# A change to a kernel

A Trainium2 kernel in Tile. Each change is traced through the code before it is run; then its result is given, and at the end why.

## The inputs

From the reference program:

~~~python
D_MODEL = 1024
BATCH = 1
SEQ = 256
DEPTH = 4
N_MIXERS = 3
N_A = (DEPTH + 2) // 3
N_B = (DEPTH + 1) // 3
N_C = DEPTH // 3
CONV_KERNEL = 31
DA_HEADS = 8
DA_HEAD_DIM = 64
Q_BLOCK = 128
GMLP_FFN = 6 * D_MODEL
GMLP_HALF = GMLP_FFN // 2
GMLP_GROUPS = 4
CHUNK = 128
FFN_DIM = ((8 * D_MODEL // 3 + 127) // 128) * 128
FFN_CONV = 3
ALPHA = (2 * DEPTH) ** 0.25
BETA = (8 * DEPTH) ** -0.25
LN_EPS = 1e-5
RMS_EPS = 1e-5
kernel_name = "hybrid_conv_diffattn_gmlp_deepnorm"
_first_inputs = setup_inputs
_narrow_inputs = setup_inputs
~~~

The reference program's inputs, by name, type and shape:

~~~text
x: float32 [1, 256, 1024]
a_w_in: float32 [2, 1024, 2048]
a_b_in: float32 [2, 2048]
a_w_dw: float32 [2, 31, 1024]
a_b_dw: float32 [2, 1024]
a_ln_g: float32 [2, 1024]
a_ln_b: float32 [2, 1024]
a_w_out: float32 [2, 1024, 1024]
a_b_out: float32 [2, 1024]
b_w_qkv: float32 [1, 1024, 3072]
b_lq1: float32 [1, 64]
b_lk1: float32 [1, 64]
b_lq2: float32 [1, 64]
b_lk2: float32 [1, 64]
b_subln_g: float32 [1, 128]
b_w_o: float32 [1, 1024, 1024]
c_w_in: float32 [1, 1024, 6144]
c_b_in: float32 [1, 6144]
c_ln_g: float32 [1, 3072]
c_ln_b: float32 [1, 3072]
c_w_s: float32 [1, 4, 128, 128]
c_b_s: float32 [1, 4, 128]
c_w_out: float32 [1, 3072, 1024]
c_b_out: float32 [1, 1024]
f_w_up: float32 [4, 1024, 5632]
f_b_up: float32 [4, 5632]
f_w_dw: float32 [4, 3, 5632]
f_b_dw: float32 [4, 5632]
f_w_down: float32 [4, 2816, 1024]
f_b_down: float32 [4, 1024]
ln_mix_g: float32 [4, 1024]
ln_mix_b: float32 [4, 1024]
ln_ffn_g: float32 [4, 1024]
ln_ffn_b: float32 [4, 1024]
~~~

## The kernel

This version passes the check below. Lines that stand in the diff are not repeated here, as marked.

~~~python
import math
from contextlib import ExitStack
import concourse.bass as bass
import concourse.tile as tile
from concourse import mybir
from concourse.masks import make_identity
from concourse._compat import with_exitstack
F32 = mybir.dt.float32
F32R = mybir.dt.float32r
BF16 = mybir.dt.bfloat16
AF = mybir.ActivationFunctionType
ALU = mybir.AluOpType
AX = mybir.AxisListType
P = 128
D = 1024
T = 256
KT = D // P
DEPTH = 4
F = 2816
NPAIR = F // 256
KW = 31
PAD = KW - 1
HEADS = 8
# ... lines 24 to 30 stand in the diff
    pe, dve, act, pool = nc.tensor, nc.vector, nc.scalar, nc.gpsimd
    const = ctx.enter_context(tc.tile_pool(name="const", bufs=1))
    wpool = ctx.enter_context(tc.tile_pool(name="wpool", bufs=4))
    vecs = ctx.enter_context(tc.tile_pool(name="vecs", bufs=1))
    small = ctx.enter_context(tc.tile_pool(name="small", bufs=8))
    accp = ctx.enter_context(tc.tile_pool(name="accp", bufs=1, space=bass.MemoryType.PSUM))
    mmp = ctx.enter_context(tc.tile_pool(name="mmp", bufs=4, space=bass.MemoryType.PSUM))
    ident = const.tile([P, P], F32, name="ident")
    make_identity(nc, ident)
    neghalf = const.tile([P, 1], F32, name="neghalf")
    pool.memset(neghalf, -0.5)
    def bank():
        return mmp.tile([P, 512], F32, name="mm", tag="mm")
    def acc_bank(t, h):
# ... lines 45 to 50 stand in the diff
        return raw
# ... lines 52 to 59 stand in the diff
    def unit_cols(w, c0, n=256, k0=0, kn=KT):
        return halves(load(cols(w, c0, n, k0, kn), kn, n), kn, n)
    def unit_rows(w, k0):
        return halves(load(w[k0 * P:(k0 + 2) * P, :].rearrange("(k p) n -> p k n", p=P), 2, D), 2, D)
    def split(dst_h, dst_l, raw):
        act.activation(out=dst_h, in_=raw, func=AF.Identity)
        dve.tensor_tensor(out=dst_l, in0=raw, in1=dst_h.bitcast(F32), op=ALU.subtract)
    def mm3(ps, lh, ll, rh, rl, start, stop):
        pe.matmul(out=ps, lhsT=lh, rhs=rh, start=start, stop=False)
        pe.matmul(out=ps, lhsT=lh, rhs=rl, start=False, stop=False)
        pe.matmul(out=ps, lhsT=ll, rhs=rh, start=False, stop=stop)
    def bcast(vec, n, name, pool_=None, bufs=None):
# ... lines 72 to 84 stand in the diff
    def rstd_of(var, eps, scale=1.0):
        ve = small.tile([P, 1], F32, name="ve")
        dve.tensor_scalar(out=ve, in0=var, scalar1=scale, scalar2=eps, op0=ALU.mult, op1=ALU.add)
        rs = small.tile([P, 1], F32, name="rs")
        pool.tensor_tensor(out=rs, in0=ve, in1=neghalf, op=ALU.pow)
        return rs
    def stats_of(chunks):
        st = small.tile([P, len(chunks), 6], F32, name="bnst", tag=f"bnst{len(chunks)}")
        for c, ap in enumerate(chunks):
            dve.bn_stats(out=st[:, c, :], in_=ap)
        mv = small.tile([P, 2], F32, name="mv")
        dve.bn_aggr(out=mv, in_=st)
        return mv, rstd_of(mv[:, 1:2], EPS)
    xa = [const.tile([P, D], F32, name=f"xa{t}") for t in range(2)]
# ... lines 99 to 127 stand in the diff
            s = slice(h * 512, (h + 1) * 512)
            dve.tensor_tensor(out=x[:, s], in0=acc[t][h], in1=x[:, s], op=ALU.add)
        mv, rs = stats_of([x[:, :512], x[:, 512:]])
# ... lines 131 to 149 stand in the diff
            for h in range(2):
# ... lines 151 to 169 stand in the diff
                hp = p.tile([P, T + 2], F32, name="hp", tag="hp", bufs=4)
                pool.memset(hp[:, 0:2], 0.0)
                act.activation(out=hp[:, 2:], in_=ps[:, :T], func=AF.Identity, bias=b_up[:, c:c + 1])
                act.activation(out=yy, in_=ps[:, :T].rearrange("p (t n) -> p t n", t=2), func=AF.Identity, scale=w2[:, c:c + 1], bias=cb[:, c:c + 1])
                for d, w_ in ((1, w1), (0, w0)):
                    dve.scalar_tensor_tensor(out=yy, in0=hp[:, d:d + T].rearrange("p (t n) -> p t n", t=2), scalar=w_[:, c:c + 1], in1=yy, op0=ALU.mult, op1=ALU.add)
            def up(pr):
                y = [p.tile([P, 2, 2, P], F32, name=f"y{s}", tag=f"y{s}") for s in range(2)]
                if pr == 0:
                    raws = [load(cols(wu, s * F), KT, 256) for s in range(2)]
                    bks = [[bank() for n in range(2)] for s in range(2)]
# ... lines 181 to 298 stand in the diff
                lk = bcast(ins["b_lk" + n][j], 64, "lk" + n, p, 1)
                dve.tensor_tensor(out=lq, in0=lq, in1=lk, op=ALU.mult)
                e = p.tile([P, 1], F32, name="le" + n, tag="le" + n, bufs=1)
                dve.reduce_sum(out=e, in_=lq, axis=AX.X)
                act.activation(out=e, in_=e, func=AF.Exp)
                es.append(e)
            nlam = p.tile([P, 1], F32, name="nlam", tag="nlam", bufs=1)
            dve.tensor_tensor(out=nlam, in0=es[0], in1=es[1], op=ALU.subtract)
            dve.tensor_scalar(out=nlam, in0=nlam, scalar1=lam_init, scalar2=-1.0, op0=ALU.add, op1=ALU.mult)
# ... lines 308 to 323 stand in the diff
            oh = p.tile([P, 2, HEADS, P], F32R, name="oh", tag="oh", bufs=1)
            ol = p.tile([P, 2, HEADS, P], F32R, name="ol", tag="ol", bufs=1)
            cnt = [0]
# ... lines 327 to 355 stand in the diff
                mx = small.tile([P, 2], F32, name="mx")
                dve.reduce_max(out=mx, in_=sv, axis=AX.X)
                dve.tensor_scalar(out=mx, in0=mx, scalar1=-0.125, scalar2=None, op0=ALU.mult)
                sm = small.tile([P, 2], F32, name="sm")
                for c in range(2):
                    act.activation(out=s[:, c, 0:nk], in_=s[:, c, 0:nk], func=AF.Exp, scale=0.125, bias=mx[:, c:c + 1], accum_out=sm[:, c:c + 1])
                rc = small.tile([P, 2], F32, name="rc")
                dve.reciprocal(out=rc, in_=sm)
                dve.tensor_tensor(out=rc[:, 1:2], in0=rc[:, 1:2], in1=nlam, op=ALU.mult)
# ... lines 365 to 377 stand in the diff
                sq = p.tile([P, P], F32, name="sq", tag="sq")
                ss = small.tile([P, 1], F32, name="ss")
# ... lines 380 to 460 stand in the diff
                    for t in range(2):
                        pe.matmul(out=sv[:, (2 * t + n) * P:(2 * t + n + 1) * P], lhsT=v[t][:, c * P:(c + 1) * P], rhs=wsT[:, c // 6, :], start=True, stop=True)
                gi = pr // 3
                sb = p.tile([P, 4, P], F32, name="sb", tag="sb", bufs=1)
                dve.tensor_tensor(out=sb, in0=sv.rearrange("p (m t) -> p m t", t=P), in1=bs[:, gi:gi + 1, :].broadcast_to([P, 4, P]), op=ALU.add)
# ... lines 466 to 508 stand in the diff
        "f_w_up", "f_b_up", "f_w_dw", "f_b_dw", "f_w_down", "f_b_down",
        "ln_mix_g", "ln_mix_b", "ln_ffn_g", "ln_ffn_b"]
def kernel(**inputs):
    import numpy as _np
    import concourse.bacc as _bacc
    from concourse.bass_utils import run_bass_kernel_spmd as _run
    nc = _bacc.Bacc("TRN2", target_bir_lowering=False, num_devices=1)
    arrays, aps = {}, {}
    for name in _INS:
        a = _np.ascontiguousarray(inputs[name])
        arrays[f"in_{name}_dram"] = a
# ... lines 520 to 525 stand in the diff
~~~

## The check

Each version is built for the chip and then run in the instruction-level simulator with its race detector on. The run must end, and the outputs must be finite and agree with the reference within bounds. A version can fail by a data race, a semaphore race, a deadlock, NaN or inf, wrong values, a read of memory that it has not written, or a refusal by the build. The simulator fills memory that was never written with NaN and refuses most reads of bytes that still belong to an earlier tile. Tile gives a tile its slot at its first write; tiles of one tag take their slots in the order in which the code first writes them, while other ready work may be reordered; a deadlock over slots is found when the kernel is built.

## Change 1, to the kernel above

~~~diff
--- before.py
+++ after.py
@@ -24,7 +24,8 @@
 HALF = 3072
 ALPHA = (2 * DEPTH) ** 0.25
 EPS = 1e-5
-PE_TAPS = 8
+PE_TAPS = 10
+PE_TAPS_LAST = (10, 18)
 @with_exitstack
 def trunk(ctx: ExitStack, tc: tile.TileContext, ins, out):
     nc = tc.nc
@@ -45,6 +46,7 @@
         return accp.tile([P, 512], F32, name=f"acc{t}{h}", tag=f"acc{t}{h}")
     def accs():
         return [[acc_bank(t, h) for h in range(2)] for t in range(2)]
+    order = {}
     def load(src, a, b):
         raw = wpool.tile([P, a, b], F32, name="raw", tag="raw")
         nc.sync.dma_start(out=raw, in_=src)
@@ -52,8 +54,11 @@
     def halves(raw, a, b):
         hi = wpool.tile([P, a, b], F32R, name="whi", tag="whi")
         lo = wpool.tile([P, a, b], F32R, name="wlo", tag="wlo")
-        act.activation(out=hi, in_=raw, func=AF.Identity)
-        dve.tensor_tensor(out=lo, in0=raw, in1=hi.bitcast(F32), op=ALU.subtract)
+        with ExitStack() as st:
+            for ins_ in order.values():
+                st.enter_context(tc.issue_after(ins_))
+            act.activation(out=hi, in_=raw, func=AF.Identity)
+            dve.tensor_tensor(out=lo, in0=raw, in1=hi.bitcast(F32), op=ALU.subtract)
         return hi, lo
     def cols(w, c0, n=256, k0=0, kn=KT):
         return w[k0 * P:(k0 + kn) * P, c0:c0 + n].rearrange("(k p) n -> p k n", p=P)
@@ -72,13 +77,17 @@
         t = (pool_ or vecs).tile([P, n], F32, name=name, tag=name, bufs=bufs)
         nc.sync.dma_start(out=t, in_=vec.rearrange("(o n) -> o n", o=1).broadcast_to([P, n]))
         return t
-    def rows_to_cols(dst, srcs):
+    def load_rows(srcs):
+        tiles = []
+        for src in srcs:
+            t = vecs.tile([P, P], F32, name="prow", tag="prow", bufs=6)
+            nc.sync.dma_start(out=t[:src.shape[0], :], in_=src)
+            tiles.append((t, src.shape[0]))
+        return tiles
+    def to_cols(dst, tiles):
         n0 = 0
         ps = bank()
-        for src in srcs:
-            r = src.shape[0]
-            t = vecs.tile([P, P], F32, name="prow", tag="prow", bufs=2)
-            nc.sync.dma_start(out=t[:r, :], in_=src)
+        for t, r in tiles:
             pe.transpose(out=ps[:, n0:n0 + r], in_=t[:r, :], identity=ident[:r, :r])
             n0 += r
         dve.tensor_copy(dst[:, :n0], ps[:, :n0])
@@ -99,29 +108,25 @@
     xT = const.tile([P, 2, KT, P], F32, name="xT")
     xT_h = const.tile([P, 2, KT, P], F32R, name="xT_h")
     xT_l = const.tile([P, 2, KT, P], F32R, name="xT_l")
-    def to_channels(t, raw):
-        pss = []
+    def to_channels(t, lv):
         for q in range(2):
-            ps = bank()
+            ps = bank() if t == 0 else acc_bank(0, q)
             psv = ps.rearrange("p (k n) -> p k n", k=4)
             for k in range(4):
                 pe.transpose(out=psv[:, k, :], in_=xa[t][:, (4 * q + k) * P:(4 * q + k + 1) * P], identity=ident)
             sl = (slice(None), t, slice(4 * q, 4 * q + 4))
-            if raw:
-                if q:
-                    act.activation(out=xT[sl], in_=psv, func=AF.Identity)
-                else:
-                    dve.tensor_copy(xT[sl], psv)
-            pss.append((xT[sl] if raw else psv, xT_h[sl], xT_l[sl]))
-        return pss
-    def split_channels(pss):
-        for src, h, l in pss:
-            split(h, l, src)
-    def residual(t, nb):
-        if nb is None:
+            if q:
+                order["act"] = act.activation(out=xT[sl], in_=psv, func=AF.Identity).ins
+            else:
+                order["dve"] = dve.tensor_copy(xT[sl], psv).ins
+        if lv["halves"]:
+            for q in range(2):
+                sl = (slice(None), t, slice(4 * q, 4 * q + 4))
+                split(xT_h[sl], xT_l[sl], xT[sl])
+        if lv["nb"] is None:
             dve.tensor_scalar(out=xa[t], in0=xa[t], scalar1=ALPHA, scalar2=None, op0=ALU.mult)
         else:
-            dve.scalar_tensor_tensor(out=xa[t], in0=xa[t], scalar=ALPHA, in1=nb, op0=ALU.mult, op1=ALU.add)
+            dve.scalar_tensor_tensor(out=xa[t], in0=xa[t], scalar=ALPHA, in1=lv["nb"], op0=ALU.mult, op1=ALU.add)
     def layer_norm(t, acc, lv):
         x = xa[t]
         for h in range(2):
@@ -131,19 +136,38 @@
         for h in range(2):
             s = slice(h * 512, (h + 1) * 512)
             dve.scalar_tensor_tensor(out=x[:, s], in0=x[:, s], scalar=mv[:, 0:1], in1=lv["g"][:, s], op0=ALU.subtract, op1=ALU.mult)
-            dve.scalar_tensor_tensor(out=x[:, s], in0=x[:, s], scalar=rs, in1=lv["b"][:, s], op0=ALU.mult, op1=ALU.add)
+        for h in range(2):
+            s = slice(h * 512, (h + 1) * 512)
+            order["dve"] = dve.scalar_tensor_tensor(out=x[:, s], in0=x[:, s], scalar=rs, in1=lv["b"][:, s], op0=ALU.mult, op1=ALU.add).ins
             if lv["last"]:
                 nc.sync.dma_start(out=out[0, t * P:(t + 1) * P, s], in_=x[:, s])
-        if not lv["last"]:
-            pss = to_channels(t, lv["raw"])
-            split_channels(pss)
-            residual(t, lv["nb"])
-    def col_mm(ps, wt_, n, t, x, k, start, stop):
-        pe.matmul(out=ps[:, t * P:(t + 1) * P], lhsT=wt_[:, k, n * P:(n + 1) * P], rhs=x[:, t, k, :], start=start, stop=stop)
-    def proj_cols(ps, wh, wl, n):
+    def finish(acc, lv, steps):
+        for s in steps[0]:
+            s()
+        layer_norm(0, acc, lv)
+        for n, s in enumerate(steps[1]):
+            if n == 3 and not lv["last"]:
+                to_channels(0, lv)
+            s()
+        if len(steps[1]) < 4 and not lv["last"]:
+            to_channels(0, lv)
+        layer_norm(1, acc, lv)
+        return lambda: to_channels(1, lv)
+    def proj_cols(ps, ws, n):
+        wh, wl = ws
         for k in range(KT):
             mm3(ps[:, :T], wh[:, k, n * P:(n + 1) * P], wl[:, k, n * P:(n + 1) * P],
                 xT_h[:, :, k, :], xT_l[:, :, k, :], k == 0, k == KT - 1)
+    def proj_cols_f32(ps, w, n, t):
+        for k in range(KT):
+            pe.matmul(out=ps[:, t * P:(t + 1) * P], lhsT=w[:, k, n * P:(n + 1) * P], rhs=xT[:, t, k, :], start=k == 0, stop=k == KT - 1)
+    def proj_tokens(ps, ws, t):
+        for k in range(KT):
+            wh, wl = ws[k // 4]
+            mm3(ps, xT_h[:, t, k, :], xT_l[:, t, k, :], wh[:, k % 4, :], wl[:, k % 4, :], k == 0, k == KT - 1)
+    def proj_tokens_f32(ps, ws, t):
+        for k in range(KT):
+            pe.matmul(out=ps, lhsT=xT[:, t, k, :], rhs=ws[k // 4][:, k % 4, :], start=k == 0, stop=k == KT - 1)
     def proj_rows(acc, t, hh, hl, ws, kl, k0, nk):
         wh, wl = ws
         for k in range(2):
@@ -151,19 +175,21 @@
                 hs = slice(h * 512, (h + 1) * 512)
                 mm3(acc[t][h], hh[:, t, kl + k, :], hl[:, t, kl + k, :], wh[:, k, hs], wl[:, k, hs], k0 + k == 0, k0 + k == nk - 1)
     def ffn_params(i):
-        prm = vecs.tile([P, 264], F32, name="prm", tag="prm", bufs=2)
         bu = ins["f_b_up"][i].rearrange("(r c) -> r c", c=P)
         bd = ins["f_b_dw"][i].rearrange("(r c) -> r c", c=P)
         wd = ins["f_w_dw"][i].rearrange("k (r c) -> k r c", c=P)
-        rows_to_cols(prm, [bu, bd, wd[0], wd[1], wd[2]])
-        cb = prm[:, 220:264]
-        dve.tensor_tensor(out=cb, in0=prm[:, 176:220], in1=prm[:, 0:44], op=ALU.mult)
-        dve.tensor_tensor(out=cb, in0=cb, in1=prm[:, 44:88], op=ALU.add)
-        return [prm[:, 44 * k:44 * (k + 1)] for k in range(6)]
-    def ffn(i, prm, lv):
+        rows = load_rows([bu, bd, wd[0], wd[1], wd[2]])
+        def turned():
+            prm = vecs.tile([P, 264], F32, name="prm", tag="prm", bufs=2)
+            to_cols(prm, rows)
+            cb = prm[:, 220:264]
+            dve.tensor_tensor(out=cb, in0=prm[:, 176:220], in1=prm[:, 0:44], op=ALU.mult)
+            dve.tensor_tensor(out=cb, in0=cb, in1=prm[:, 44:88], op=ALU.add)
+            return [prm[:, 44 * k:44 * (k + 1)] for k in range(6)]
+        return turned
+    def ffn(i, prm, lv, turn, nxt):
         with tc.tile_pool(name=f"ffn{i}", bufs=2) as p:
             b_up, _, w0, w1, w2, cb = prm
-            acc = accs()
             wu, wdn = ins["f_w_up"][i], ins["f_w_down"][i]
             pend = []
             def taps(ps, c, yy):
@@ -181,118 +207,182 @@
                     for t in range(2):
                         for s in range(2):
                             for n in range(2):
-                                for k in range(KT):
-                                    col_mm(bks[s][n], raws[s], n, t, xT, k, k == 0, k == KT - 1)
+                                proj_cols_f32(bks[s][n], raws[s], n, t)
+                        if t == 0:
+                            turn()
                     for s in range(2):
                         for n in range(2):
                             taps(bks[s][n], s * 22 + n, y[s][:, :, n, :])
                 else:
                     for s in range(2):
-                        hi, lo = unit_cols(wu, s * F + pr * 256)
+                        ws = unit_cols(wu, s * F + pr * 256)
                         for n in range(2):
                             ps = bank()
-                            proj_cols(ps, hi, lo, n)
+                            proj_cols(ps, ws, n)
                             taps(ps, s * 22 + pr * 2 + n, y[s][:, :, n, :])
                 act.activation(out=y[0], in_=y[0], func=AF.Silu)
                 dve.tensor_tensor(out=y[0], in0=y[0], in1=y[1], op=ALU.mult)
-                hh = p.tile([P, 2, 2, P], F32R, name="hh", tag="hh", bufs=4)
-                hl = p.tile([P, 2, 2, P], F32R, name="hl", tag="hl", bufs=4)
+                hh = p.tile([P, 2, 2, P], F32R, name="hh", tag="hh", bufs=5)
+                hl = p.tile([P, 2, 2, P], F32R, name="hl", tag="hl", bufs=5)
                 split(hh, hl, y[0])
                 pend.append((pr, hh, hl))
-            def down(items):
-                ws = [unit_rows(wdn, 2 * pr) for pr, _, _ in items]
-                for t in range(2):
-                    for (pr, hh, hl), w in zip(items, ws):
-                        proj_rows(acc, t, hh, hl, w, 0, 2 * pr, 22)
-                    if items[-1][0] == NPAIR - 1:
-                        layer_norm(t, acc, lv)
+            def down(pr, hh, hl, w, t):
+                proj_rows(acc, t, hh, hl, w, 0, 2 * pr, 22)
             for pr in range(NPAIR):
                 up(pr)
-                if pr >= 2 and pr < NPAIR - 1:
-                    down([pend.pop(0)])
-            down(pend)
-    def proj_out(hh, hl, w, lv):
-        acc = accs()
-        ws = [unit_rows(w, 2 * q) for q in range(4)]
-        for t in range(2):
-            for q in range(4):
-                proj_rows(acc, t, hh, hl, ws[q], 2 * q, 2 * q, KT)
-            layer_norm(t, acc, lv)
+                if pr == 0:
+                    acc = accs()
+                if pr == 3 and nxt:
+                    nxt = nxt()
+                if pr == 6 and nxt:
+                    nxt = nxt()
+                if pr >= 3 and pr < NPAIR - 1:
+                    it = pend.pop(0)
+                    w = unit_rows(wdn, 2 * it[0])
+                    for t in range(2):
+                        down(*it, w, t)
+            its = [(*it, unit_rows(wdn, 2 * it[0])) for it in pend]
+            return finish(acc, lv, [[lambda it=it, t=t: down(*it, t) for it in its] for t in range(2)]), nxt
     def conv_params(j):
-        prm = vecs.tile([P, 40 + KW * 8], F32, name="cprm", tag="cprm", bufs=1)
         rws = [ins["a_b_in"][j].rearrange("(r c) -> r c", c=P)] + \
               [ins[n][j].rearrange("(r c) -> r c", c=P) for n in ("a_b_dw", "a_ln_g", "a_ln_b")]
         wrow = ins["a_w_dw"][j].rearrange("k (r c) -> (k r) c", c=P)
-        rows_to_cols(prm, rws + [wrow[0:124], wrow[124:248]])
-        return prm
-    def conv(j, prm, lv):
+        rows = load_rows(rws + [wrow[0:124], wrow[124:248]])
+        def turned():
+            prm = vecs.tile([P, 40 + KW * 8], F32, name="cprm", tag="cprm")
+            to_cols(prm, rows)
+            return prm
+        return turned
+    def conv_weights(j, pr):
+        return [load(cols(ins["a_w_in"][j], s * D + pr * 256), KT, 256) for s in (1, 0)]
+    def conv(j, prm, lv, turn, nxt, w_first):
         with tc.tile_pool(name=f"conv{j}", bufs=2) as p:
-            b_in, b_dw, lg, lb, wt = prm[:, 0:16], prm[:, 16:24], prm[:, 24:32], prm[:, 32:40], prm[:, 40:]
             hp = p.tile([P, KT, PAD + T], F32, name="chp", tag="chp", bufs=1)
             pool.memset(hp[:, :, 0:PAD], 0.0)
             cv = p.tile([P, KT, T], F32, name="cv", tag="cv", bufs=1)
-            win = ins["a_w_in"][j]
-            def tap(c, k):
-                return hp[:, c, k:k + T], wt[:, k * 8 + c:k * 8 + c + 1]
-            for pr in range(4):
-                wa, wg = load(cols(win, pr * 256), KT, 256), load(cols(win, D + pr * 256), KT, 256)
-                bks = [[bank() for s in range(2)] for n in range(2)]
+            wout = ins["a_w_out"][j]
+            def project(pr, ws=None):
+                ws = ws or conv_weights(j, pr)
+                bks = [[acc_bank(n, s) if pr == 1 else bank() for s in range(2)] for n in range(2)]
                 for t in range(2):
-                    for n in range(2):
-                        for s, w_ in ((1, wg), (0, wa)):
-                            for k in range(KT):
-                                col_mm(bks[n][s], w_, n, t, xT, k, k == 0, k == KT - 1)
+                    for n, s in ((0, 0), (1, 0), (0, 1), (1, 1)) if pr == 0 and t == 0 else ((0, 0), (0, 1), (1, 0), (1, 1)):
+                        proj_cols_f32(bks[n][s], ws[s], n, t)
+                    if pr == 0 and t == 0:
+                        turn()
+                return bks
+            b0 = project(0, w_first)
+            if callable(prm):
+                prm = prm()
+            b_in, b_dw, lg, lb, wt = prm[:, 0:16], prm[:, 16:24], prm[:, 24:32], prm[:, 32:40], prm[:, 40:]
+            def glu(pr, bks):
                 for n in range(2):
                     c = 2 * pr + n
                     sg = p.tile([P, T], F32, name="sg", tag="sg")
-                    act.activation(out=sg, in_=bks[n][1][:, :T], func=AF.Sigmoid, bias=b_in[:, 8 + c:9 + c])
-                    dve.scalar_tensor_tensor(out=hp[:, c, PAD:], in0=bks[n][0][:, :T], scalar=b_in[:, c:c + 1], in1=sg, op0=ALU.add, op1=ALU.mult)
-                for k in range(PE_TAPS, KW):
+                    act.activation(out=sg, in_=bks[n][0][:, :T], func=AF.Sigmoid, bias=b_in[:, 8 + c:9 + c])
+                    dve.scalar_tensor_tensor(out=hp[:, c, PAD:], in0=bks[n][1][:, :T], scalar=b_in[:, c:c + 1], in1=sg, op0=ALU.add, op1=ALU.mult)
+            def w_tap(c, k):
+                return wt[:, k * 8 + c:k * 8 + c + 1]
+            def dve_taps(pr, k0, k1, t0=0, t1=T, first=PE_TAPS):
+                for k in range(k0, k1):
                     for c in (2 * pr, 2 * pr + 1):
-                        y = cv[:, c, :]
-                        x_, w_ = tap(c, k)
-                        if k == PE_TAPS:
-                            dve.tensor_scalar(out=y, in0=x_, scalar1=w_, scalar2=b_dw[:, c:c + 1], op0=ALU.mult, op1=ALU.add)
+                        y, x_ = cv[:, c, t0:t1], hp[:, c, k + t0:k + t1]
+                        if k == first:
+                            dve.tensor_scalar(out=y, in0=x_, scalar1=w_tap(c, k), scalar2=b_dw[:, c:c + 1], op0=ALU.mult, op1=ALU.add)
                         else:
-                            dve.scalar_tensor_tensor(out=y, in0=x_, scalar=w_, in1=y, op0=ALU.mult, op1=ALU.add)
-            tm = [[acc_bank(t, h) for h in range(2)] for t in range(2)]
+                            dve.scalar_tensor_tensor(out=y, in0=x_, scalar=w_tap(c, k), in1=y, op0=ALU.mult, op1=ALU.add)
             def region(c, t):
                 return tm[t][c // 4][:, (c % 4) * P:(c % 4 + 1) * P]
-            for c in range(KT):
-                for k in range(PE_TAPS):
-                    dg = p.tile([P, P], F32, name="dg", tag="dg", bufs=16)
-                    act.activation(out=dg, in_=ident, func=AF.Identity, scale=wt[:, k * 8 + c:k * 8 + c + 1])
-                    for t in range(2):
-                        pe.matmul(out=region(c, t), lhsT=hp[:, c, k + t * P:k + (t + 1) * P], rhs=dg, start=c % 4 == 0 and k == 0, stop=False)
-            for c in range(KT):
+            def pe_taps(pr, k0, k1, ts=(0, 1)):
+                for k in range(k0, k1):
+                    for c in (2 * pr, 2 * pr + 1):
+                        dg = p.tile([P, P], F32, name="dg", tag="dg", bufs=12)
+                        act.activation(out=dg, in_=ident, func=AF.Identity, scale=w_tap(c, k))
+                        for t in ts:
+                            pe.matmul(out=region(c, t), lhsT=hp[:, c, k + t * P:k + (t + 1) * P], rhs=dg, start=c % 4 == 0 and k == 0, stop=False)
+            def add_rest(pr, t):
+                for c in (2 * pr, 2 * pr + 1):
+                    pe.matmul(out=region(c, t), lhsT=cv[:, c, t * P:(t + 1) * P], rhs=ident, start=False, stop=c % 4 == 3)
+            n0, n1 = PE_TAPS_LAST
+            KM = (PE_TAPS + KW) // 2
+            glu(0, b0)
+            dve_taps(0, PE_TAPS, KM)
+            b1 = project(1)
+            glu(1, b1)
+            dve_taps(0, KM, KW)
+            tm = accs()
+            dve_taps(1, PE_TAPS, KM)
+            b2 = project(2)
+            nxt = nxt()
+            glu(2, b2)
+            dve_taps(1, KM, KW)
+            pe_taps(0, 0, PE_TAPS)
+            pe_taps(1, 0, PE_TAPS)
+            b3 = project(3)
+            dve_taps(2, PE_TAPS, KM)
+            glu(3, b3)
+            nxt = nxt()
+            ws = [unit_rows(wout, 0)]
+            dve_taps(2, KM, KW)
+            pe_taps(2, 0, PE_TAPS)
+            pe_taps(3, 0, n0)
+            ws.append(unit_rows(wout, 2))
+            for pr in range(3):
                 for t in range(2):
-                    pe.matmul(out=region(c, t), lhsT=cv[:, c, t * P:(t + 1) * P], rhs=ident, start=False, stop=c % 4 == 3)
+                    add_rest(pr, t)
+            dve_taps(3, n0, KW, 0, P, n0)
+            add_rest(3, 0)
             z = [p.tile([P, D], F32, name=f"z{t}", tag=f"z{t}", bufs=1) for t in range(2)]
-            sw = p.tile([P, 2, KT, P], F32, name="sw", tag="sw", bufs=1)
             hh = p.tile([P, 2, KT, P], F32R, name="chh", tag="chh", bufs=1)
             hl = p.tile([P, 2, KT, P], F32R, name="chl", tag="chl", bufs=1)
             def normalise(t):
                 mv, rs = stats_of([tm[t][0], tm[t][1]])
                 for h in range(2):
-                    dve.tensor_scalar(out=z[t][:, h * 512:(h + 1) * 512], in0=tm[t][h], scalar1=mv[:, 0:1], scalar2=rs, op0=ALU.subtract, op1=ALU.mult)
+                    order["dve"] = dve.tensor_scalar(out=z[t][:, h * 512:(h + 1) * 512], in0=tm[t][h], scalar1=mv[:, 0:1], scalar2=rs, op0=ALU.subtract, op1=ALU.mult).ins
+            def activate(t):
                 for q in range(2):
                     ps = bank()
                     for n in range(4):
                         pe.transpose(out=ps[:, n * P:(n + 1) * P], in_=z[t][:, (4 * q + n) * P:(4 * q + n + 1) * P], identity=ident)
+                    sw = p.tile([P, 4, P], F32, name="sw", tag="sw")
                     for n in range(4):
                         c = 4 * q + n
-                        act.activation(out=sw[:, t, c, :], in_=ps[:, n * P:(n + 1) * P], func=AF.Silu, scale=lg[:, c:c + 1], bias=lb[:, c:c + 1])
+                        act.activation(out=sw[:, n, :], in_=ps[:, n * P:(n + 1) * P], func=AF.Silu, scale=lg[:, c:c + 1], bias=lb[:, c:c + 1])
                     sl = (slice(None), t, slice(4 * q, 4 * q + 4))
-                    split(hh[sl], hl[sl], sw[sl])
-            for t in range(2):
-                normalise(t)
-            proj_out(hh, hl, ins["a_w_out"][j], lv)
-    def attention(li, j, lv):
+                    split(hh[sl], hl[sl], sw)
+            normalise(0)
+            pe_taps(3, n0, n1, (1,))
+            dve_taps(3, n1, KW, P, T, n1)
+            activate(0)
+            add_rest(3, 1)
+            normalise(1)
+            ws += [unit_rows(wout, 4), unit_rows(wout, 6)]
+            acc = accs()
+            def step(t, q):
+                proj_rows(acc, t, hh, hl, ws[q], 2 * q, 2 * q, KT)
+                if t == 0 and q == 1:
+                    activate(1)
+            return finish(acc, lv, [[lambda t=t, q=q: step(t, q) for q in range(4)] for t in range(2)]), nxt
+    def attention_params(li, j):
+        rows = load_rows([ins["b_subln_g"][j:j + 1, :]])
+        lam_init = 0.8 - 0.6 * math.exp(-0.3 * li)
+        def turned():
+            sub = vecs.tile([P, 8], F32, name="sub")
+            to_cols(sub, rows)
+            dve.tensor_scalar(out=sub[:, 1:2], in0=sub[:, 0:1], scalar1=1.0 - lam_init, scalar2=None, op0=ALU.mult)
+            return sub
+        return turned
+    def attention(li, j, sub, lv, turn, nxt):
         lam_init = 0.8 - 0.6 * math.exp(-0.3 * li)
         with tc.tile_pool(name=f"attn{j}", bufs=2) as p:
-            sub = p.tile([P, 8], F32, name="sub", tag="sub", bufs=1)
-            rows_to_cols(sub, [ins["b_subln_g"][j:j + 1, :]])
-            dve.tensor_scalar(out=sub[:, 1:2], in0=sub[:, 0:1], scalar1=1.0 - lam_init, scalar2=None, op0=ALU.mult)
+            w = ins["b_w_qkv"][j]
+            v = p.tile([P, 2, D], F32, name="v", tag="v", bufs=1)
+            raws = [load(cols(w, 2 * D, 512, 4 * kk, 4), 4, 512) for kk in range(2)]
+            for t in range(2):
+                ps = bank()
+                proj_tokens_f32(ps, raws, t)
+                if t == 0:
+                    turn()
+                act.activation(out=v[:, t, 0:512], in_=ps, func=AF.Identity)
             es = []
             for n in ("1", "2"):
                 lq = bcast(ins["b_lq" + n][j], 64, "lq" + n, p, 1)
@@ -308,16 +398,11 @@
             mask = p.tile([P, 2 * P], F32, name="mask", tag="mask", bufs=1)
             pool.memset(mask, 0.0)
             pool.affine_select(out=mask[:, P:], in_=mask[:, P:], pattern=[[-1, P]], compare_op=ALU.is_ge, fill=-1e30, base=0, channel_multiplier=1)
-            w = ins["b_w_qkv"][j]
-            v = p.tile([P, 2, D], F32, name="v", tag="v", bufs=1)
-            ws = [[unit_cols(w, 2 * D + c * 512, 512, 4 * kk, 4) for kk in range(2)] for c in range(2)]
+            ws = [unit_cols(w, 2 * D + 512, 512, 4 * kk, 4) for kk in range(2)]
             for t in range(2):
-                for c in range(2):
-                    vp = bank()
-                    for kt in range(KT):
-                        wh, wl = ws[c][kt // 4]
-                        mm3(vp, xT_h[:, t, kt, :], xT_l[:, t, kt, :], wh[:, kt % 4, :], wl[:, kt % 4, :], kt == 0, kt == KT - 1)
-                    act.activation(out=v[:, t, c * 512:(c + 1) * 512], in_=vp, func=AF.Identity)
+                ps = bank()
+                proj_tokens(ps, ws, t)
+                act.activation(out=v[:, t, 512:], in_=ps, func=AF.Identity)
             qz = [p.tile([P, 2, T], F32, name=f"qz{n}", tag=f"qz{n}", bufs=1) for n in range(4)]
             for q in qz:
                 pool.memset(q, 0.0)
@@ -327,29 +412,29 @@
             def abank():
                 cnt[0] += 1
                 return acc_bank(cnt[0] % 4 // 2, cnt[0] % 2)
-            def project(hp_):
+            def projections(hp_):
                 wq = unit_cols(w, hp_ * 256)
                 wk = unit_cols(w, D + hp_ * 256)
-                res = []
-                for n in range(2):
+                res = [[None, None], [None, None]]
+                def q_step(n):
                     ps = bank()
-                    proj_cols(ps, *wq, n)
-                    q_ = qz[(2 * hp_ + n) % 4]
+                    proj_cols(ps, wq, n)
+                    q_ = res[n][0] = qz[(2 * hp_ + n) % 4]
                     for c in range(2):
                         act.activation(out=q_[c * 64:(c + 1) * 64, c, :], in_=ps[c * 64:(c + 1) * 64, :T], func=AF.Identity)
+                def k_step(n):
                     ps = bank()
-                    proj_cols(ps, *wk, n)
-                    k_ = p.tile([P, T], F32, name="kT", tag="kT", bufs=4)
+                    proj_cols(ps, wk, n)
+                    k_ = res[n][1] = p.tile([P, T], F32, name="kT", tag="kT", bufs=4)
                     act.activation(out=k_, in_=ps[:, :T], func=AF.Identity)
-                    res.append((q_, k_))
-                return res
+                return res, [lambda: q_step(0), lambda: k_step(0), lambda: q_step(1), lambda: k_step(1)]
             def weights(qT, kT, t):
                 nk = (t + 1) * P
                 ps = abank()
                 psv = ps.rearrange("p (c n) -> p c n", c=2)[:, :, 0:nk]
                 for c in range(2):
                     pe.matmul(out=psv[:, c, :], lhsT=qT[:, c, t * P:(t + 1) * P], rhs=kT[:, 0:nk], start=True, stop=True)
-                s = p.tile([P, 2, T], F32, name="s", tag="s", bufs=3)
+                s = p.tile([P, 2, T], F32, name="s", tag="s", bufs=4)
                 sv = s[:, :, 0:nk]
                 mk = mask[:, 2 * P - nk:].unsqueeze(1).broadcast_to([P, 2, nk])
                 dve.tensor_tensor(out=sv, in0=psv, in1=mk, op=ALU.add)
@@ -365,13 +450,15 @@
                 dve.tensor_scalar(out=s[:, 0, 0:nk], in0=s[:, 0, 0:nk], scalar1=rc[:, 0:1], scalar2=None, op0=ALU.mult)
                 dve.scalar_tensor_tensor(out=s[:, 0, 0:nk], in0=s[:, 1, 0:nk], scalar=rc[:, 1:2], in1=s[:, 0, 0:nk], op0=ALU.mult, op1=ALU.add)
                 return s
-            def values(h, s, t, on):
+            def turn_weights(s, t):
                 nk = (t + 1) * P
                 pa = abank()
                 for kb in range(t + 1):
                     pe.transpose(out=pa[:, kb * P:(kb + 1) * P], in_=s[:, 0, kb * P:(kb + 1) * P], identity=ident)
-                aT = p.tile([P, T], F32, name="aT", tag="aT")
+                aT = p.tile([P, T], F32, name="aT", tag="aT", bufs=4)
                 dve.tensor_copy(aT[:, 0:nk], pa[:, 0:nk])
+                return aT
+            def values(h, aT, t, on):
                 po = abank()
                 for kb in range(t + 1):
                     pe.matmul(out=po[:, 0:P], lhsT=aT[:, kb * P:(kb + 1) * P], rhs=v[:, kb, h * P:(h + 1) * P], start=kb == 0, stop=kb == t)
@@ -380,81 +467,115 @@
                 act.activation(out=sq, in_=po[:, 0:P], func=AF.Square, accum_out=ss)
                 rs = rstd_of(ss, EPS, 1.0 / P)
                 act.activation(out=on[:, t, :], in_=po[:, 0:P], func=AF.Identity, scale=rs)
-            def heads(hp_, qk):
+            def turn_head(h, on):
+                ps = abank()
+                for t in range(2):
+                    pe.transpose(out=ps[:, t * P:(t + 1) * P], in_=on[:, t, :], identity=ident)
+                pst = ps[:, :T].rearrange("p (t n) -> p t n", t=2)
+                act.activation(out=oh[:, :, h, :], in_=pst, func=AF.Identity, scale=sub[:, 1:2])
+                dve.scalar_tensor_tensor(out=ol[:, :, h, :], in0=pst, scalar=sub[:, 1:2], in1=oh[:, :, h, :].bitcast(F32), op0=ALU.mult, op1=ALU.subtract)
+            def run(pair, pieces, before):
+                hp_, qk = pair
                 sw = [[weights(qk[n][0], qk[n][1], t) for t in range(2)] for n in range(2)]
+                pieces[0]()
+                before()
+                pieces[1]()
+                aT = [[turn_weights(sw[n][t], t) for t in range(2)] for n in range(2)]
+                pieces[2]()
+                on = [p.tile([P, 2, P], F32, name="on", tag="on", bufs=3) for n in range(2)]
                 for n in range(2):
-                    h = 2 * hp_ + n
-                    on = p.tile([P, 2, P], F32, name="on", tag="on")
                     for t in range(2):
-                        values(h, sw[n][t], t, on)
-                    ps = abank()
-                    for t in range(2):
-                        pe.transpose(out=ps[:, t * P:(t + 1) * P], in_=on[:, t, :], identity=ident)
-                    pst = ps[:, :T].rearrange("p (t n) -> p t n", t=2)
-                    act.activation(out=oh[:, :, h, :], in_=pst, func=AF.Identity, scale=sub[:, 1:2])
-                    dve.scalar_tensor_tensor(out=ol[:, :, h, :], in0=pst, scalar=sub[:, 1:2], in1=oh[:, :, h, :].bitcast(F32), op0=ALU.mult, op1=ALU.subtract)
-            qk = project(0)
-            for hp_ in range(4):
-                nxt = project(hp_ + 1) if hp_ < 3 else None
-                heads(hp_, qk)
-                qk = nxt
-            proj_out(oh, ol, ins["b_w_o"][j], lv)
-    def gmlp(j, lv):
-        with tc.tile_pool(name=f"gmlp{j}", bufs=2) as p:
-            bu = p.tile([P, 24], F32, name="gbu", tag="gbu", bufs=1)
-            rows_to_cols(bu, [ins["c_b_in"][j][0:HALF].rearrange("(r c) -> r c", c=P)])
-            wsT = p.tile([P, 4, P], F32, name="wsT", tag="wsT", bufs=1)
-            rows_to_cols(wsT.rearrange("p g t -> p (g t)"), [ins["c_w_s"][j, gi] for gi in range(4)])
+                        values(2 * hp_ + n, aT[n][t], t, on[n])
+                pieces[3]()
+                def end():
+                    for n in range(2):
+                        turn_head(2 * hp_ + n, on[n])
+                return end
+            qk, st = projections(0)
+            for s in st:
+                s()
+            prm = nxt()
+            end = lambda: None
+            for hp_ in range(3):
+                nqk, st = projections(hp_ + 1)
+                end = run((hp_, qk), st, end)
+                qk = nqk
+            prm = prm()
+            wo = [unit_rows(ins["b_w_o"][j], 2 * q) for q in range(4)]
+            abank = bank
+            acc = accs()
+            def step(t, q):
+                proj_rows(acc, t, oh, ol, wo[q], 2 * q, 2 * q, KT)
+            end = run((3, qk), [lambda: step(0, 0), lambda: step(0, 1), lambda: step(0, 2), lambda: None], end)
+            return finish(acc, lv, [[lambda: step(1, 0), end, lambda: step(0, 3)], [lambda q=q: step(1, q) for q in (1, 2, 3)]]), prm
+    def gmlp_params(j):
+        rows_b = load_rows([ins["c_b_in"][j][0:HALF].rearrange("(r c) -> r c", c=P)])
+        rows_w = load_rows([ins["c_w_s"][j, gi] for gi in range(4)])
+        bs = vecs.tile([P, 4, P], F32, name="bs")
+        nc.sync.dma_start(out=bs, in_=ins["c_b_s"][j].rearrange("(o g) t -> o g t", o=1).broadcast_to([P, 4, P]))
+        def turned():
+            bu = vecs.tile([P, 24], F32, name="gbu")
+            to_cols(bu, rows_b)
+            wsT = vecs.tile([P, 4, P], F32, name="wsT")
+            to_cols(wsT.rearrange("p g t -> p (g t)"), rows_w)
             for gi in range(4):
                 pool.affine_select(out=wsT[:, gi, :], in_=wsT[:, gi, :], pattern=[[1, P]], compare_op=ALU.is_ge, fill=0.0, base=0, channel_multiplier=-1)
-            bs = p.tile([P, 4, P], F32, name="bs", tag="bs", bufs=1)
-            nc.sync.dma_start(out=bs, in_=ins["c_b_s"][j].rearrange("(o g) t -> o g t", o=1).broadcast_to([P, 4, P]))
+            return bu, wsT, bs
+        return turned
+    def gmlp(j, prm, lv, turn, nxt):
+        bu, wsT, bs = prm
+        with tc.tile_pool(name=f"gmlp{j}", bufs=2) as p:
             w = ins["c_w_in"][j]
             v = [p.tile([P, HALF], F32, name=f"gv{t}", tag=f"gv{t}", bufs=1) for t in range(2)]
             st = [p.tile([P, 6, 6], F32, name=f"gst{t}", tag=f"gst{t}", bufs=1) for t in range(2)]
-            def v_chunks(cl):
-                ws, bv = {}, {}
-                for c in cl:
-                    bv[c] = bcast(ins["c_b_in"][j][HALF + c * 512:HALF + (c + 1) * 512], 512, "gbv", p, 2)
-                    ws[c] = [unit_cols(w, HALF + c * 512, 512, 4 * kk, 4) for kk in range(2)]
+            def v_chunk(c):
+                cs = slice(c * 512, (c + 1) * 512)
+                src = [cols(w, HALF + c * 512, 512, 4 * kk, 4) for kk in range(2)]
+                ws = [load(s, 4, 512) if c == 0 else halves(load(s, 4, 512), 4, 512) for s in src]
+                bv = bcast(ins["c_b_in"][j][HALF + c * 512:HALF + (c + 1) * 512], 512, "gvec", p, 3)
                 for t in range(2):
-                    for c in cl:
-                        cs = slice(c * 512, (c + 1) * 512)
-                        vp = bank()
-                        for kt in range(KT):
-                            wh, wl = ws[c][kt // 4]
-                            mm3(vp, xT_h[:, t, kt, :], xT_l[:, t, kt, :], wh[:, kt % 4, :], wl[:, kt % 4, :], kt == 0, kt == KT - 1)
-                        dve.tensor_tensor(out=v[t][:, cs], in0=vp, in1=bv[c], op=ALU.add)
-                        act.activation(out=v[t][:, cs], in_=v[t][:, cs], func=AF.Gelu)
-                        dve.bn_stats(out=st[t][:, c, :], in_=v[t][:, cs])
-            v_chunks([0, 1])
-            for c in range(2, 6):
-                v_chunks([c])
+                    vp = bank()
+                    if c == 0:
+                        proj_tokens_f32(vp, ws, t)
+                        if t == 0:
+                            turn()
+                    else:
+                        proj_tokens(vp, ws, t)
+                    dve.tensor_tensor(out=v[t][:, cs], in0=vp, in1=bv, op=ALU.add)
+                    act.activation(out=v[t][:, cs], in_=v[t][:, cs], func=AF.Gelu)
+                    dve.bn_stats(out=st[t][:, c, :], in_=v[t][:, cs])
+            v_chunk(0)
+            for c in range(1, 6):
+                v_chunk(c)
+            pend = []
+            us = {}
+            def project(pr):
+                ws = unit_cols(w, pr * 256)
+                u = us[pr] = p.tile([P, 2, 2, P], F32, name="u", tag="u", bufs=3)
+                for n in range(2):
+                    c = 2 * pr + n
+                    ps = bank()
+                    proj_cols(ps, ws, n)
+                    act.activation(out=u[:, :, n, :], in_=ps[:, :T].rearrange("p (t n) -> p t n", t=2), func=AF.Gelu, bias=bu[:, c:c + 1])
+            project(0)
             mvs = []
             for t in range(2):
                 mv = small.tile([P, 2], F32, name="mv")
                 dve.bn_aggr(out=mv, in_=st[t])
                 mvs.append((mv, rstd_of(mv[:, 1:2], EPS)))
-            for c in range(6):
+            def normalise(c):
                 cs = slice(c * 512, (c + 1) * 512)
-                gv = bcast(ins["c_ln_g"][j][cs], 512, "glg", p, 1)
-                bv = bcast(ins["c_ln_b"][j][cs], 512, "glb", p, 1)
+                gv = bcast(ins["c_ln_g"][j][cs], 512, "gvec", p, 3)
+                bv = bcast(ins["c_ln_b"][j][cs], 512, "gvec", p, 3)
                 for t in range(2):
                     mv, rs = mvs[t]
                     dve.scalar_tensor_tensor(out=v[t][:, cs], in0=v[t][:, cs], scalar=mv[:, 0:1], in1=gv, op0=ALU.subtract, op1=ALU.mult)
                     dve.scalar_tensor_tensor(out=v[t][:, cs], in0=v[t][:, cs], scalar=rs, in1=bv, op0=ALU.mult, op1=ALU.add)
             acc = accs()
-            pend = []
             def gate(pr):
-                hi, lo = unit_cols(w, pr * 256)
-                u = p.tile([P, 2, 2, P], F32, name="u", tag="u", bufs=3)
+                u = us.pop(pr)
                 hh = p.tile([P, 2, 2, P], F32R, name="ghh", tag="ghh", bufs=4)
                 hl = p.tile([P, 2, 2, P], F32R, name="ghl", tag="ghl", bufs=4)
-                for n in range(2):
-                    c = 2 * pr + n
-                    ps = bank()
-                    proj_cols(ps, hi, lo, n)
-                    act.activation(out=u[:, :, n, :], in_=ps[:, :T].rearrange("p (t n) -> p t n", t=2), func=AF.Gelu, bias=bu[:, c:c + 1])
                 sv = bank()
                 for n in range(2):
                     c = 2 * pr + n
@@ -466,43 +587,52 @@
                 dve.tensor_tensor(out=u, in0=sb.rearrange("p (t n) q -> p t n q", t=2), in1=u, op=ALU.mult)
                 split(hh, hl, u)
                 pend.append((pr, hh, hl))
-            def down(items):
-                ws = [unit_rows(ins["c_w_out"][j], 2 * pr) for pr, _, _ in items]
-                for t in range(2):
-                    for (pr, hh, hl), w_ in zip(items, ws):
-                        proj_rows(acc, t, hh, hl, w_, 0, 2 * pr, 24)
-                    if items[-1][0] == 11:
-                        layer_norm(t, acc, lv)
+            def down(pr, hh, hl, w_, t):
+                proj_rows(acc, t, hh, hl, w_, 0, 2 * pr, 24)
+            normalise(0)
             for pr in range(12):
+                if pr in (4, 8):
+                    nxt = nxt()
+                if pr < 11:
+                    project(pr + 1)
+                if pr % 2 == 0 and pr < 10:
+                    normalise(pr // 2 + 1)
                 gate(pr)
                 if pr >= 2 and pr < 11:
-                    down([pend.pop(0)])
-            down(pend)
+                    it = pend.pop(0)
+                    w_ = unit_rows(ins["c_w_out"][j], 2 * it[0])
+                    for t in range(2):
+                        down(*it, w_, t)
+            its = [(*it, unit_rows(ins["c_w_out"][j], 2 * it[0])) for it in pend]
+            return finish(acc, lv, [[lambda it=it, t=t: down(*it, t) for it in its] for t in range(2)]), nxt
     mix_bias = [ins["a_b_out"][0], None, ins["c_b_out"][0], ins["a_b_out"][1]]
-    def ln_vectors(kind, i, nbias, raw, last=False):
+    def ln_vectors(kind, i, nbias, halves_, last=False):
         return {"g": bcast(ins[f"ln_{kind}_g"][i], D, "lng"), "b": bcast(ins[f"ln_{kind}_b"][i], D, "lnb"),
-                "nb": None if nbias is None else bcast(nbias, D, "nb"), "raw": raw, "last": last}
-    for t in range(2):
+                "nb": None if nbias is None else bcast(nbias, D, "nb"), "halves": halves_, "last": last}
+    def load_x(t):
         nc.sync.dma_start(out=xa[t], in_=ins["x"][0, t * P:(t + 1) * P, :])
-    nb = bcast(mix_bias[0], D, "nb")
-    for t in range(2):
-        to_channels(t, True)
-        residual(t, nb)
-    cprm = conv_params(0)
+    load_x(0)
+    first = {"halves": False}
+    w_first = conv_weights(0, 0)
+    load_x(1)
+    prm = conv_params(0)
+    first["nb"] = bcast(mix_bias[0], D, "nb")
+    to_channels(0, first)
+    def turn():
+        to_channels(1, first)
     for i in range(DEPTH):
         lv = ln_vectors("mix", i, ins["f_b_down"][i], True)
-        prm = ffn_params(i)
+        nxt = lambda i=i: ffn_params(i)
         if i % 3 == 0:
-            conv(i // 3, cprm, lv)
+            turn, prm = conv(i // 3, prm, lv, turn, nxt, w_first if i == 0 else None)
         elif i % 3 == 1:
-            attention(i, i // 3, lv)
+            turn, prm = attention(i, i // 3, prm, lv, turn, nxt)
         else:
-            gmlp(i // 3, lv)
+            turn, prm = gmlp(i // 3, prm, lv, turn, nxt)
         last = i == DEPTH - 1
-        lv = ln_vectors("ffn", i, None if last else mix_bias[i + 1], (i + 1) % 3 == 0, last)
-        if (i + 1) % 3 == 0 and not last:
-            cprm = conv_params((i + 1) // 3)
-        ffn(i, prm, lv)
+        lv = ln_vectors("ffn", i, None if last else mix_bias[i + 1], (i + 1) % 3 != 0, last)
+        nxt = [lambda: conv_params((i + 1) // 3), lambda: attention_params(i + 1, (i + 1) // 3), lambda: gmlp_params((i + 1) // 3)][(i + 1) % 3]
+        turn, prm = ffn(i, prm, lv, turn, None if last else nxt)
 _INS = ["x", "a_w_in", "a_b_in", "a_w_dw", "a_b_dw", "a_ln_g", "a_ln_b", "a_w_out", "a_b_out",
         "b_w_qkv", "b_lq1", "b_lk1", "b_lq2", "b_lk2", "b_subln_g", "b_w_o",
         "c_w_in", "c_b_in", "c_ln_g", "c_ln_b", "c_w_s", "c_b_s", "c_w_out", "c_b_out",
@@ -520,6 +650,7 @@
         aps[name] = nc.dram_tensor(f"in_{name}_dram", a.shape, mybir.dt.from_np(a.dtype), kind="ExternalInput").ap()
     out = nc.dram_tensor("out_0_dram", (1, T, D), F32, kind="ExternalOutput").ap()
     with tile.TileContext(nc) as tc:
-        trunk(tc, aps, out)
+        with tc.manual_schedule(engines={mybir.EngineType.PE}):
+            trunk(tc, aps, out)
     r = _run(nc, [arrays], core_ids=[0])
     return r.results[0]["out_0_dram"]
~~~

### Trace

1. The diff, hunk by hunk.
 - `PE_TAPS` goes 8 to 10, and `PE_TAPS_LAST = (10, 18)` is new.
 - `order` and `tc.issue_after` wrap the two instructions of `halves` (tags `whi`, `wlo`).
 - `rows_to_cols` splits into `load_rows` (`prow`, 6 slots) and `to_cols` (one `bank()`, tag `mm`).
 - `to_channels(t, lv)` takes `bank()` for t=0 and `acc_bank(0, q)` for t=1; `finish` returns the t=1 half as `turn`.
 - New projection helpers in f32 and split form.
 - `ffn`: `turn`, `nxt`, `hh`/`hl` 5 slots.
 - `conv`: projections interleaved with taps, parameters turned late for j=0.
 - `attention`: pieces between heads, `abank = bank` late.
 - `gmlp`: `gvec` 3 slots, `us`, parameters in `vecs`.
 - The main loop hands `turn` and `prm` along; PE is under `manual_schedule`.

2. Space, because pools grew. Bytes per partition:
 - `const`: 512+32+8192+24576 = 33312.
 - `wpool`: 3 tags × 4 × 8192 = 98304.
 - `vecs`: 12288 (`lng`, `lnb`, `nb`) + 3072 (`prow`) + 2112 (`prm`) + 1152 (`cprm`) + 32 + 96 + 2048 + 2048 = 22848.
 - `small`: about 2304.
 - Together 156768.
 - The conv pool: 9152+8192+2048+6144+8192+4096+16384 = 54208, total 210976.
 - The gmlp pool: 24576+320+6144+6144+16384+2048 = 55616, total 212384.
 - The Trainium skill's SBUF page gives about 208 KiB usable, 212992 bytes. Both fit, gmlp narrowly, by a few hundred bytes.
 - PSUM: 4 `accp` banks + 4 `mmp` banks = 8, exactly the bank count.

3. `order`: can the edges make a cycle? Each recorded instruction is traced before the `halves` that names it, and the edge stays on one engine in program order. Edges that all point backwards in program order cannot form a cycle alone.

4. The start of the program, by hand. `load_x(0)`, `w_first = conv_weights(0, 0)` (two `raw` slots of 4), `load_x(1)`, then `prm = conv_params(0)`. This last call runs `load_rows` with six sources (`a_b_in`, three vectors, `wrow[0:124]`, `wrow[124:248]`): six `prow` tiles, six slots. It returns the function `turned`; nothing has been transposed yet.
 `to_channels(0, first)` takes `mm` tiles 1 and 2; each is read by a copy into `xT`, so both are released.

5. `conv(0, prm, lv, turn, nxt, w_first)`. `b0 = project(0, w_first)` evaluates `acc_bank(n, s) if pr == 1 else bank()` with pr=0: four `mm` tiles. At t=0 the order is (0,0),(1,0),(0,1),(1,1), so all four get their first write, and with it their slots, before `turn()`. With `mmp` at `bufs=4` every slot is now held.
 `turn()` runs `to_channels(1, first)`, which takes `acc_bank(0, 0)` and `acc_bank(0, 1)`: tags `acc00`, `acc01`, so no `mm` slot is asked for. Then t=1 writes columns 128 to 255 of the same four banks. Its `start` clears bits, not the data of columns 0 to 127, whose group has stopped; those values stay.

6. What comes between that and the readers of `b0`?
 `if callable(prm): prm = prm()`
 For j=0 `prm` is the function from step 4, so `turned()` runs: `cprm` tile, then `to_cols(prm, rows)`, which does `ps = bank()` and `pe.transpose(out=ps[:, n0:n0 + r], ...)` six times. That is a fifth live `mm` tile. Which slot can it get?
 The readers of `b0` are in `glu(0, b0)`, written further down: `act.activation(out=sg, in_=bks[n][0][:, :T], func=AF.Sigmoid, bias=b_in[:, 8 + c:9 + c])` and the `scalar_tensor_tensor` reading `bks[n][1]` with `scalar=b_in[:, c:c + 1]`. No other instruction reads these four tiles, and a tile is released only after all its accessors.

7. Could reordering lift `glu` above the transposes? `b_in = prm[:, 0:16]` is a slice of `cprm`, written only by `dve.tensor_copy(dst[:, :n0], ps[:, :n0])` from the fifth `mm` tile. So the sigmoid needs `cprm`, `cprm` needs the transposes, the transposes need an `mm` slot, and each `mm` slot needs `glu(0)`. That is a data dependence, not merely an order of priority.
 Could the fifth tile get its slot ahead of one of the four? Tiles of a tag are first written in code order, and PE is additionally scheduled as written; the four t=0 groups come first. The six transposes also cannot go anywhere but that one bank. The ring is closed.

8. Is a slot left from `to_channels(0, first)`? Those two tiles come back, but only make the count 4 free before step 5; four are then taken. Free for the fifth: 0.

9. The remaining places, briefly.
 - `conv(1)`: `prm` comes turned out of `ffn` at `pr == 6`, where a bank is free between projections; `callable(prm)` concerns a tile there. This route does not meet the ring.
 - `ffn`: `pend` reaches 4 after `up(3)`, seven pops at pr=3..9 leave 4 for `finish`; 5 `hh` slots and 4 `whi` slots suffice. In `up(0)` four banks are held across `turn()`, which takes acc banks; `taps` then use a `prm` already turned.
 - `attention`, last pair: `step(0, 2)` reads heads 4 and 5, written by `before()` ahead of it; heads 6 and 7 come from `end` before `step(0, 3)`.
 - `gmlp`: `gvec` holds at most two vectors of one `normalise`, with 3 slots. `project(pr + 1)` keeps two or fewer `u` live, against 3.

10. Ranking. The space totals fit, though narrowly, and the late heads of attention are written before they are read. The ring in steps 5 to 7 holds on every schedule: four projection banks of the first convolution wait for parameters whose transposes wait for one of those banks. It stands at the first stage, so the forecast is that building the schedule finds a deadlock over the `mm` slots, before anything runs.

Verdict before the run: it deadlocks (chance of passing: 3 in 100).

### Result

The version deadlocked.

~~~text
DeadlockException: Deadlock detected!
Tile mm_214 (needed by I-215, InstMatmult from kernel.py::91) is waiting for a slot of tag 'mm' (without tag= or offset=, a tile's tag is its name) of pool 'mmp' (bufs=4); all of that tag's slots are held by mm_132, mm_133, mm_134, mm_135.
Tile prow_444 (needed by I-445, InstDMACopy from kernel.py::84) is waiting for a slot of tag 'prow' (without tag= or offset=, a tile's tag is its name) of pool 'vecs' (bufs=6); all of that tag's slots are held by prow_101, prow_103, prow_93, prow_95, prow_97, prow_99.
Tile raw_642 (needed by I-643, InstDMACopy from kernel.py::52) is waiting for a slot of tag 'raw' (without tag= or offset=, a tile's tag is its name) of pool 'wpool' (bufs=4); all of that tag's slots are held by raw_248, raw_250, raw_372, raw_374.
Tile lng_1310 (needed by I-1311, InstDMACopy from kernel.py::78) is waiting for a slot of tag 'lng' (without tag= or offset=, a tile's tag is its name) of pool 'vecs' (bufs=1); all of that tag's slots are held by lng_120.
Tile lnb_1312 (needed by I-1313, InstDMACopy from kernel.py::78) is waiting for a slot of tag 'lnb' (without tag= or offset=, a tile's tag is its name) of pool 'vecs' (bufs=1); all of that tag's slots are held by lnb_122.
Tile nb_3271 (needed by I-3272, InstDMACopy from kernel.py::78) is waiting for a slot of tag 'nb' (without tag= or offset=, a tile's tag is its name) of pool 'vecs' (bufs=1); all of that tag's slots are held by nb_124.
If the tiles on a line above must be live at the same time, raise bufs= for their tag or give some of them another tag.
  line 652, in kernel: with tile.TileContext(nc) as tc:
~~~

## Trying a fix

Steps 5 to 7 already found this ring. `mm_214` is the bank that `to_cols` asks for at line 91, and `mm_132` to `mm_135` are the four banks of `b0`, kept for `glu(0, b0)`, which needs `cprm`. The late `prm = prm()` needs another bank; `acc10` is idle there and preserves that order.

~~~diff
--- before.py
+++ after.py
@@ -85,7 +85,7 @@
             tiles.append((t, src.shape[0]))
         return tiles
-    def to_cols(dst, tiles):
+    def to_cols(dst, tiles, ps=None):
         n0 = 0
-        ps = bank()
+        ps = bank() if ps is None else ps
         for t, r in tiles:
             pe.transpose(out=ps[:, n0:n0 + r], in_=t[:r, :], identity=ident[:r, :r])
@@ -249,7 +249,7 @@
         wrow = ins["a_w_dw"][j].rearrange("k (r c) -> (k r) c", c=P)
         rows = load_rows(rws + [wrow[0:124], wrow[124:248]])
-        def turned():
+        def turned(ps=None):
             prm = vecs.tile([P, 40 + KW * 8], F32, name="cprm", tag="cprm")
-            to_cols(prm, rows)
+            to_cols(prm, rows, ps)
             return prm
         return turned
@@ -273,5 +273,5 @@
             b0 = project(0, w_first)
             if callable(prm):
-                prm = prm()
+                prm = prm(acc_bank(1, 0))
             b_in, b_dw, lg, lb, wt = prm[:, 0:16], prm[:, 16:24], prm[:, 24:32], prm[:, 32:40], prm[:, 40:]
             def glu(pr, bks):
~~~

The six transposes use `acc10`, while `turn()` uses only `acc00` and `acc01`. The copy into `cprm` frees `acc10` before `project(1)` asks for it, so `glu(0, b0)` can release all four `mm` slots. The other tags in the message should follow. No SBUF is added. Later parameter turns still take `bank()`, where one is free. The remaining risk is a hidden second fault, such as the narrow gmlp space total or the `order` edges. Chance of passing: 83 in 100.

The patched version passed the check.

The run confirms that moving the six transposes to `acc10` opens the ring and that no second fault stood behind it in the simulator; the patched version was not run on a chip. The patch cures the fault and keeps the late turning of the parameters. It gives up little: the tile of `project(1)` with that tag now waits for the copy into `cprm`. By the code, `acc11` is idle there too.

## Why change 1 failed

The rule, from the check's description and the message: a tile keeps its slot until every accessor is done, so the readers that would free a slot of a full tag must not need the new tile of that tag first, be it by data or by an engine's fixed order; a new tile that is only written above them in the code may wait while they run. In the earlier passing kernel `conv_params(0)` turned its rows before `conv` took any bank, and the four projection banks could always be read.

On a chip. The build stops while the instructions are being ordered, so no program exists and nothing reaches a chip.

The trace in hindsight. Steps 5 to 7 decided it, and they hold: step 5 counts the held banks, step 6 finds one more asked for, and step 7 tests reordering and closes it by data dependence. The space totals of step 2 recount to 210976 and 212384; the patched version, which adds no SBUF tile, shows that the kernel fits. Step 9's clearing of `conv(1)`, `ffn`, `attention` and `gmlp` is borne out by that version too, within the simulator.

To carry over. When a parameter transpose is moved to after a projection, count the live tiles of its PSUM tag at that point, and check whether the instructions that would free those slots need the very parameters being transposed.
